# A change to a kernel

A Trainium2 kernel in Tile. Each change is traced through the code before it is run; then its result is given, and at the end why.

## The inputs

From the reference program:

~~~python
D_MODEL = 2048
BATCH = 1
SEQ = 256
DEPTH = 2
N_A_LAYERS = DEPTH // 2
N_B_LAYERS = DEPTH - N_A_LAYERS
MEM_LEN = 256
MEM_HEADS = 4
MEM_HEAD_DIM = 128
MEM_WIDTH = MEM_HEADS * MEM_HEAD_DIM
MIX_WIDTH = D_MODEL
POOL_WIDTH = MIX_WIDTH - MEM_WIDTH
POOL_WINDOWS = (2, 4, 8, 16)
N_POOL_GROUPS = len(POOL_WINDOWS)
POOL_GROUP = POOL_WIDTH // N_POOL_GROUPS
DIFF_HEAD_DIM = 64
DIFF_V_DIM = 2 * DIFF_HEAD_DIM
DIFF_HEADS = POOL_WIDTH // DIFF_V_DIM
DIFF_QK_WIDTH = DIFF_HEADS * DIFF_HEAD_DIM
DIFF_V_WIDTH = DIFF_HEADS * DIFF_V_DIM
KV_WIDTH = 2 * DIFF_QK_WIDTH + DIFF_V_WIDTH
ROPE_THETA = 500000.0
ROPE_DIM = DIFF_HEAD_DIM // 4
D_FF = 4 * D_MODEL
Q_BLOCK = 128
EPS = 1e-6
NEG_INF = -1e30
kernel_name = 'yoco_pool_diffattn_memory_hybrid'
_drawn_inputs = setup_inputs
def setup_inputs(seed: int = 0) -> dict:
    key = jax.random.key(seed)
    ks = jax.random.split(key, 20)
    f32 = jnp.float32
    def nrm(k, shape, scale):
        return jax.random.normal(k, shape, f32) * scale
    def gain(k, shape, noise=0.02):
        return 1.0 + noise * jax.random.normal(k, shape, f32)
    return {
        'x': nrm(ks[0], (BATCH, SEQ, D_MODEL), 1.0),
        'mem': nrm(ks[1], (BATCH, MEM_LEN, D_MODEL), 1.0),
        'mix_norm': gain(ks[2], (DEPTH, D_MODEL)),
        'w_in': nrm(ks[3], (DEPTH, D_MODEL, MIX_WIDTH), D_MODEL ** -0.5),
        'w_out': nrm(ks[4], (DEPTH, MIX_WIDTH, D_MODEL), 0.5 * MIX_WIDTH ** -0.5),
        'mem_norm': gain(ks[5], (DEPTH, D_MODEL)),
        'w_mem_kv': nrm(ks[6], (DEPTH, D_MODEL, 2 * MEM_WIDTH), D_MODEL ** -0.5),
        'mem_q_norm': gain(ks[7], (DEPTH, MEM_HEAD_DIM)),
        'mem_k_norm': gain(ks[8], (DEPTH, MEM_HEAD_DIM)),
        'ffn_norm': gain(ks[9], (DEPTH, D_MODEL)),
        'w_ff1': nrm(ks[10], (DEPTH, D_MODEL, D_FF), D_MODEL ** -0.5),
        'w_ff2': nrm(ks[11], (DEPTH, D_FF, D_MODEL), 0.5 * D_FF ** -0.5),
        'pool_w': nrm(ks[12], (N_A_LAYERS, N_POOL_GROUPS, POOL_GROUP, POOL_GROUP), POOL_GROUP ** -0.5),
        'pool_scale': gain(ks[13], (N_A_LAYERS, POOL_WIDTH), 0.1),
        'kv_norm': gain(ks[14], (D_MODEL,)),
        'w_kv': nrm(ks[15], (D_MODEL, KV_WIDTH), D_MODEL ** -0.5),
        'k_norm': gain(ks[16], (DIFF_HEAD_DIM,)),
        'q_norm': gain(ks[17], (N_B_LAYERS, DIFF_HEAD_DIM)),
        'diff_lambda': nrm(ks[18], (N_B_LAYERS, 4, DIFF_HEAD_DIM), 0.1),
        'subln_norm': gain(ks[19], (N_B_LAYERS, DIFF_V_DIM)),
    }
def setup_inputs(seed=0):
    import zlib
    import numpy as np
    out = dict(_drawn_inputs(seed))
    spreads = {}
    factors = {'mix_norm': 6.318,
     'mem_norm': 8.0,
     'mem_q_norm': 8.0,
     'mem_k_norm': 8.0,
     'ffn_norm': 3.539,
     'kv_norm': 8.0,
     'k_norm': 8.0,
     'q_norm': 8.0,
     'subln_norm': 8.0}
    for name, (base, spread) in spreads.items():
        noise = np.random.default_rng([zlib.crc32(name.encode()), seed]).standard_normal(out[name].shape)
        drawn = base * np.exp(spread * noise) if base else spread * noise
        out[name] = __import__('jax').numpy.asarray(drawn.astype(out[name].dtype))
    for name, factor in factors.items():
        out[name] = (out[name] * factor).astype(out[name].dtype)
    return out
~~~

## The kernel

This version passes the check below. Parts that the changes do not touch are left out, as marked.

~~~python
import math
from contextlib import ExitStack
import numpy as np
import concourse.bass as bass
import concourse.tile as tile
from concourse import mybir
from concourse._compat import with_exitstack
F32 = mybir.dt.float32
F32R = mybir.dt.float32r
BF16 = mybir.dt.bfloat16
AF = mybir.ActivationFunctionType
ALU = mybir.AluOpType
AX = mybir.AxisListType
PSUM = bass.MemoryType.PSUM
P = 128
T = 256
NK = 16
HEADS = 12
EPS = 1e-6
LAM_INIT = 0.8 - 0.6 * math.exp(-0.3)
NH = 725
NBLK = 5796
# ... lines 23 to 32 stand in the diff
    def __init__(self, nc, wst, wpool):
        self.nc, self.wst, self.wpool = nc, wst, wpool
        self.order = []
        self.pos = 0
        self.loaded = 0
        self.raw = {}
        self.split = {}
        self.done = 0
    def load(self, upto):
        while self.loaded < min(upto, NH):
# ... lines 43 to 49 stand in the diff
        nq = NBLK // 4
        while self.done < min(q + 1 + self.AHEAD, nq):
            i = self.done
            self.load(i // 2 + 3)
            src = self.raw[i // 2][:, (i % 2) * 512 : (i % 2) * 512 + 512]
            hi = self.wpool.tile([P, 512], F32R, tag="hi", bufs=5, name=f"hi{i}")
            lo = self.wpool.tile([P, 512], F32R, tag="lo", bufs=5, name=f"lo{i}")
            self.nc.scalar.copy(hi, src)
            self.nc.vector.tensor_sub(lo, src, hi.bitcast(F32))
            self.split[i] = (hi, lo)
            if i % 2:
                del self.raw[i // 2]
            self.done += 1
    def block(self, what):
        q, j = divmod(self.pos, 4)
        self.fill(q)
        self.order.append(what)
        self.pos += 1
        hi, lo = self.split[q]
        s = slice(j * P, j * P + P)
        if j == 3:
            del self.split[q]
        return hi[:, s], lo[:, s]
    def wide(self, what):
        q, j = divmod(self.pos, 4)
        assert j == 0
        self.fill(q)
        self.order.append(what)
# ... lines 78 to 84 stand in the diff
    wp = ctx.enter_context(tc.tile_pool(name="wp", bufs=1))
    tp = ctx.enter_context(tc.tile_pool(name="tp", bufs=1))
    pp = ctx.enter_context(tc.tile_pool(name="pp", bufs=1, space=PSUM))
    nc.scalar.preload_act_table_set("natural_log_exp_and_others")
    feed = Feed(nc, wst, wp)
    pend = {}
    now = [0]
    def at(d, fn):
        pend.setdefault(now[0] + d, []).append(fn)
    def tick():
        now[0] += 1
        for fn in pend.pop(now[0], []):
            fn()
# ... lines 98 to 104 stand in the diff
    def stt(out, a, s, b, op0, op1, **kw):
# ... lines 106 to 118 stand in the diff
    ones_b = cp.tile([P, P], F32, name="ones_b")
    eps = cp.tile([P, 1], F32, name="eps")
    lnc = cp.tile([P, 1], F32, name="lnc")
    nc.vector.memset(ones_d, 1.0 / 2048)
    nc.vector.memset(eps, EPS)
    nc.vector.memset(lnc, LNC)
    nc.gpsimd.memset(ones_h, 1.0 / 128)
    nc.gpsimd.memset(ones_b, 0.0)
    nc.gpsimd.memset(ones_b[0:64, 0:64], 1.0 / 64)
    nc.gpsimd.memset(ones_b[64:128, 64:128], 1.0 / 64)
    def gcol(c):
        return param[:, c : c + 1]
    def rsqrt(out, mean):
        l = vt("rs_l")
        nc.scalar.activation(l, mean, AF.Ln, bias=eps)
        h = vt("rs_h")
        nc.scalar.activation(h, l, AF.Exp, bias=lnc, scale=-0.5)
        t = vt("rs_t")
        nc.scalar.activation(t, h, AF.Square)
# ... lines 138 to 143 stand in the diff
        nc.scalar.activation(dst[:, 0:T], src, AF.Copy, scale=g)
        stt(dst[:, T : 2 * T], src, g, dst[:, 0:T].bitcast(F32), ALU.mult, ALU.subtract)
    def split_plain(dst, src):
        nc.scalar.copy(dst[:, 0:T], src)
        nc.vector.tensor_sub(dst[:, T : 2 * T], src, dst[:, 0:T].bitcast(F32))
    def a_part(ps, w, l, n, ks, xs, first=True, last=True):
        for i, k in enumerate(ks):
            hi, lo = feed.block((w, l, k, n, 1))
            nc.tensor.matmul(ps, hi, xs[:, k, :], start=first and i == 0, stop=False)
            nc.tensor.matmul(
                ps[:, T : 2 * T], lo, xs[:, k, 0:T], start=False, stop=last and i == len(ks) - 1
            )
            if feed.pos % 4 == 0:
                tick()
    def c_tile(ps, w, l, n, ks, xs):
        for i, k in enumerate(ks):
            hi, lo = feed.block((w, l, k, n, 1))
            nc.tensor.matmul(ps[:, 0:T], hi, xs[:, k, 0:T], start=i == 0, stop=False)
            nc.tensor.matmul(ps[:, 0:T], hi, xs[:, k, T : 2 * T], start=False, stop=False)
# ... lines 163 to 187 stand in the diff
    def columns(name, bc):
        t = pp.tile([P, 512], F32, tag="t", bufs=1, name="tc_" + name)
        for i in range(2):
# ... lines 191 to 198 stand in the diff
        nc.scalar.activation(sq, raw, AF.Square)
        def stats():
            st = stat("st_mn")
            nc.tensor.matmul(st, ones_h, sq, start=True, stop=True)
# ... lines 203 to 222 stand in the diff
        def turn():
            t4 = pp.tile([P, 2, T], F32, tag="t", bufs=1, name="mt")
            for mb in range(2):
                for t in range(2):
                    nc.tensor.transpose(
                        t4[:, mb, t * P : t * P + P], e[:, t, mb * P : mb * P + P], ident
                    )
            nc.scalar.copy(pT, t4)
        def pv():
            o = pp.tile([P, T], F32, tag="o", bufs=1, name="mo")
            for mb in range(2):
# ... lines 234 to 260 stand in the diff
        def up(q):
            z = sp.tile([P, NK, 512], F32R, tag=sz[q % 2], name=f"z{l}_{q}")
            zs[q] = z
            for i in range(NK):
# ... lines 265 to 279 stand in the diff
            for n in range(NK):
                ps = mmt("ff2")
                for i in range(NK):
                    hi, lo = feed.block(("w_ff2", l, q * NK + i, n, 1))
                    nc.tensor.matmul(ps, hi, z[:, i, :], start=i == 0, stop=False)
                    nc.tensor.matmul(
                        ps[:, T : 2 * T], lo, z[:, i, 0:T], start=False, stop=i == NK - 1
                    )
                    if feed.pos % 4 == 0:
                        tick()
                resid_add(ps, n)
                if done:
                    done(n)
# ... lines 293 to 300 left out
    big = sp.tile([P, 6144], F32, tag="big", name="big0")
# ... lines 302 to 306 left out
    mk = big[:, 3264:4288].rearrange("p (h t) -> p h t", h=4)
    ebuf = [
        big[:, 4288 + i * 512 : 4800 + i * 512].rearrange("p (a t) -> p a t", a=2) for i in range(2)
    ]
    pTb = big[:, 5312:5824].rearrange("p (a t) -> p a t", a=2)
    for u in ups:
# ... lines 313 to 376 stand in the diff
        up = ups[g % 2]
# ... lines 378 to 384 stand in the diff
            d = 1 << s
            lo = 2 * d - 1
            nxt = sbs[s % 2]
            nc.vector.tensor_add(nxt[:, :, lo:], cur[:, :, lo:], cur[:, :, lo - d : 272 - d])
            cur = nxt
        res = sbs[(g + 1) % 2][:, :, 16:]
        stt(res, cur[:, :, 16:], 1.0 / w, up[:, :, 16:], ALU.mult, ALU.subtract)
        inv = const[:, C_INV : C_INV + w].unsqueeze(1).to_broadcast([P, 3, w])
        nc.vector.tensor_mul(res[:, :, 0:w], cur[:, :, 16 : 16 + w], inv)
# ... lines 394 to 402 stand in the diff
                nc.tensor.matmul(ps[:, 0:T], hi, x_i[:, 0:T], start=i == 0, stop=False)
                nc.tensor.matmul(ps[:, 0:T], hi, x_i[:, T : 2 * T], start=False, stop=False)
# ... lines 405 to 412 stand in the diff
    group_u(1)
# ... lines 414 to 428 stand in the diff
    down(lambda n: resid_done(n, [(x_kv, G_KV), (x_mx, G_MIX + 16)]))
    kv = sp.tile([P, 6144], F32, tag="big", name="big1")
    kT = kv[:, 0:3072].rearrange("p (c t) -> p c t", c=12)
    vv = kv[:, 3072:6144].rearrange("p (a d) -> p a d", a=2)
    def rope_tables(g, scale):
        tabs = []
        for i, c in enumerate((C_COS, C_SIN)):
            t = cp.tile([P, T], F32, tag=f"rope{i}", name=f"rope{i}")
            nc.vector.tensor_scalar(
                out=t, in0=const[:, c : c + T], scalar1=gcol(g + i), scalar2=scale,
                op0=ALU.mult, op1=ALU.mult,
            )
# ... lines 441 to 447 stand in the diff
        nc.scalar.activation(sq, raw, AF.Square)
        sh = vt("qk_sh")
        nc.vector.stream_shuffle(sh, raw, swap)
        t1 = vt("qk_t1")
        nc.gpsimd.tensor_mul(t1, raw, tabs[0])
        nc.vector.tensor_mul(sh, sh, tabs[1])
        t3 = vt("qk_t3")
        nc.vector.tensor_add(t3, t1, sh)
        def stats():
            st = stat("st_qk")
            nc.tensor.matmul(st, ones_b, sq, start=True, stop=True)
            y = vt("qk_y")
            rsqrt(y, st)
            nc.vector.tensor_mul(dst, t3, y)
        at(lag, stats)
    mems1 = sp.tile([P, NK, 512], F32R, tag="S0", name="mems1")
    def mem_again(p):
        t = wp.tile([P, 4, T], F32, tag="raw", bufs=3, name="memraw1")
        nc.sync.dma_start(t, memT[:, 4 * p : 4 * p + 4, :])
        for k in range(4):
            at(
                6 + 2 * k,
# ... lines 470 to 491 stand in the diff
    mqg1 = mem_gain(1)
# ... lines 493 to 499 stand in the diff
    for t in range(2):
        nc.scalar.activation(mv1[:, t, :], ps[t], AF.Copy, scale=mem_c[0][:, t : t + 1])
    e1b = [att[:, 2048 + i * 512 : 2560 + i * 512].rearrange("p (m t) -> p m t", m=2) for i in range(2)]
    e0b = [att[:, 3072 + i * 256 : 3328 + i * 256].rearrange("p (m t) -> p m t", m=2) for i in range(2)]
    ab = [att[:, 3584 + i * 384 : 3968 + i * 384] for i in range(2)]
    aTb = [att[:, 4352 + i * 384 : 4736 + i * 384] for i in range(2)]
# ... lines 506 to 533 stand in the diff
            for m, q in enumerate((q1, q2)):
                kk = kT[hh : hh + 64, 6 * m + j, :]
                nc.tensor.matmul(s1[:, m, :], q[hh : hh + 64, P:T], kk, start=True, stop=False)
                nc.tensor.matmul(s1[:, m, P:T], idb, mkb, start=False, stop=True)
            for m, q in enumerate((q1, q2)):
# ... lines 539 to 556 stand in the diff
                stt(dst, e[:, 0, :], zr[:, 2 * i : 2 * i + 1], e[:, 1, :], ALU.mult, ALU.add)
        def turn():
            t3 = pp.tile([P, 384], F32, tag="t", bufs=1, name="dt")
            for i in range(3):
# ... lines 561 to 624 stand in the diff
    c = np.zeros((P, NCST), np.float32)
    c[:, C_ID : C_ID + P] = np.eye(P)
    c[:, C_MASK : C_MASK + P] = np.where(np.arange(P)[None, :] > np.arange(P)[:, None], -1e30, 0.0)
    pos = np.arange(T, dtype=np.float32)
    inv = np.float32(500000.0) ** (-(np.arange(8, dtype=np.float32) * np.float32(2.0)) / np.float32(16.0))
    ang = (pos[:, None] * inv[None, :].astype(np.float32)).astype(np.float32)
    cos, sin = np.cos(ang).T, np.sin(ang).T
# ... lines 632 to 639 left out
def _params(a):
    p = np.zeros((P, NPAR), np.float32)
    for l in range(2):
        p[:, G_MIX + 16 * l : G_MIX + 16 * l + 16] = a["mix_norm"][l].reshape(16, P).T
        p[:, G_MEM + 16 * l : G_MEM + 16 * l + 16] = a["mem_norm"][l].reshape(16, P).T
        p[:, G_FFN + 16 * l : G_FFN + 16 * l + 16] = a["ffn_norm"][l].reshape(16, P).T
        p[:, G_MQ + l] = a["mem_q_norm"][l]
        p[:, G_MK + l] = a["mem_k_norm"][l]
    p[:, G_KV : G_KV + 16] = a["kv_norm"].reshape(16, P).T
    p[:, G_PS : G_PS + 12] = a["pool_scale"][0].reshape(12, P).T
    turn = np.arange(64)
    turn[0:8], turn[8:16] = np.arange(8, 16), np.arange(0, 8)
    for c, g in ((G_QN, a["q_norm"][0]), (G_KN, a["k_norm"])):
        for b in (0, 64):
# ... lines 654 to 660 stand in the diff
    from concourse.bass_utils import run_bass_kernel_spmd as _run
    a = {k: np.asarray(v) for k, v in inputs.items()}
    def chunks(v):
        return np.ascontiguousarray(v.reshape(T, NK, P).transpose(2, 1, 0))
    arrays = {
# ... lines 666 to 671 stand in the diff
    args = [
        nc.dram_tensor(n, v.shape, mybir.dt.from_np(v.dtype), kind="ExternalInput").ap()
        for n, v in arrays.items()
    ]
    args.append(nc.dram_tensor("in_w", (NH, P, 1024), F32, kind="ExternalInput").ap())
    args.append(nc.dram_tensor("out_y", (P, NK, T), F32, kind="ExternalOutput").ap())
    with tile.TileContext(nc) as tc:
        order = trunk(tc, *args)
    w = np.zeros((NH, P, 1024), np.float32)
    mats = {n: a[n] for n in ("w_in", "w_out", "w_mem_kv", "w_ff1", "w_ff2")}
# ... lines 682 to 693 left out
~~~

## The check

Each version is built for the chip and then run in the instruction-level simulator with its race detector on. The run must end, and the outputs must be finite and agree with the reference within bounds. A version can fail by a data race, a semaphore race, a deadlock, NaN or inf, wrong values, a read of memory that it has not written, or a refusal by the build. The simulator fills memory that was never written with NaN and refuses most reads of bytes that still belong to an earlier tile. Tile gives a tile its slot at its first write; tiles of one tag take their slots in the order in which the code first writes them, while other ready work may be reordered; a deadlock over slots is found when the kernel is built. The race detector takes semaphore waits and drains, with what follows from them, as order. Queue order serves between TensorE's matmuls and transposes, except in the row-tile case below; on another engine it does not order a compute instruction's write after an earlier compute instruction's read, whatever the distance. It also counts as data races, when nothing orders them, two engines on one PSUM bank and 32-partition quadrant, reads included; two matmuls from different row tiles of one tiling mode into one bank and quadrant; and two Pool instructions in which different Q7 cores both read or both write the same 16 partitions, the cores being counted from each operand's start partition. A wait on an engine's compute instruction covers its earlier compute instructions. Most reads of SBUF or PSUM bytes last written under another tensor's name are refused, padding included.

## Change 1, to the kernel above

~~~diff
--- before.py
+++ after.py
@@ -23,10 +23,11 @@
 CN = 0.5 ** (1.0 / 3.0)
 LNC = math.log(CN)
 G_MIX, G_MEM, G_FFN, G_KV = 0, 32, 64, 96
-G_PS, G_MQ, G_MK, G_QN, G_KN, G_SUB, G_LAM = 112, 124, 126, 128, 130, 132, 133
-NPAR = G_LAM + 256
+G_PS, G_MQ, G_MK, G_QN, G_KN, G_SUB = 112, 124, 126, 128, 130, 132
+NPAR = 133
 C_ID, C_MASK, C_COS, C_SIN, C_INV = 0, 128, 256, 512, 768
 NCST = 784
+NLAM = 256
 WIN = (2, 4, 8, 16)
 class Feed:
     AHEAD = 4
@@ -43,7 +44,10 @@
             h = self.loaded
             n = min(1024, (NBLK - 8 * h) * P)
             t = self.wpool.tile([P, 1024], F32, tag="raw", bufs=3, name=f"raw{h}")
-            self.nc.sync.dma_start(t[:, :n], self.wst[h, :, :n])
+            step = 512 if h == 0 else 1024
+            for c in range(0, n, step):
+                m = min(step, n - c)
+                self.nc.sync.dma_start(t[:, c : c + m], self.wst[h, :, c : c + m])
             self.raw[h] = t
             self.loaded += 1
     def fill(self, q):
@@ -78,7 +82,7 @@
         self.pos += 4
         return self.split.pop(q)
 @with_exitstack
-def trunk(ctx: ExitStack, tc: tile.TileContext, xT, memT, par, cst, wst, yT):
+def trunk(ctx: ExitStack, tc: tile.TileContext, xT, memT, par, lam, cst, wst, yT):
     nc = tc.nc
     cp = ctx.enter_context(tc.tile_pool(name="cp", bufs=1))
     sp = ctx.enter_context(tc.tile_pool(name="sp", bufs=1))
@@ -98,7 +102,7 @@
     def flush():
         while pend:
             tick()
-    def vt(name, bufs=12):
+    def vt(name, bufs=9):
         return tp.tile([P, T], F32, tag="v", bufs=bufs, name=name)
     def mmt(name):
         return pp.tile([P, 512], F32, tag="mm", bufs=3, name=name)
@@ -106,13 +110,22 @@
         nc.vector.scalar_tensor_tensor(out=out, in0=a, scalar=s, in1=b, op0=op0, op1=op1, **kw)
     param = cp.tile([P, NPAR], F32, name="param")
     const = cp.tile([P, NCST], F32, name="const")
-    nc.gpsimd.dma_start(param, par)
-    memraw = sp.tile([P, 2 * NK, T], F32, tag="S1", name="memraw")
-    for p in range(4):
-        nc.sync.dma_start(memraw[:, 4 * p : 4 * p + 4, :], memT[:, 4 * p : 4 * p + 4, :])
-        feed.load(min(p + 1, 3))
+    lamt = cp.tile([P, NLAM], F32, name="lamt")
+    memraw = sp.tile([P, NK, T], F32, tag="S1", name="memraw")
+    resid = cp.tile([P, NK, T], F32, name="resid")
+    nc.sync.dma_start(param, par)
+    def load_mem(k, n):
+        nc.sync.dma_start(memraw[:, k : k + n, :], memT[:, k : k + n, :])
+    def load_x(k, n):
+        nc.sync.dma_start(resid[:, k : k + n, :], xT[:, k : k + n, :])
+    load_mem(0, 1)
+    feed.load(1)
+    load_mem(1, 2)
+    feed.load(2)
+    load_mem(3, 2)
+    feed.load(3)
     nc.gpsimd.dma_start(const, cst)
-    resid = cp.tile([P, NK, T], F32, name="resid")
+    nc.gpsimd.dma_start(lamt, lam)
     ident = const[:, C_ID : C_ID + P]
     ones_d = cp.tile([P, P], F32, name="ones_d")
     ones_h = cp.tile([P, P], F32, name="ones_h")
@@ -138,6 +151,14 @@
         t2 = vt("rs_t2")
         stt(t2, mean, EPS, t, ALU.add, ALU.mult)
         stt(out, t2, 3.0 * CN * CN, h, ALU.subtract, ALU.mult, reverse0=True)
+    def rsqrt_cols(out, v):
+        n = v.shape[-1]
+        w = [tp.tile([P, 8], F32, tag="w8", bufs=8, name="rc")[:, :n] for _ in range(4)]
+        nc.scalar.activation(w[0], v, AF.Ln)
+        nc.scalar.activation(w[1], w[0], AF.Exp, bias=lnc, scale=-0.5)
+        nc.vector.tensor_mul(w[2], w[1], w[1])
+        nc.vector.tensor_mul(w[3], w[2], v)
+        stt(out, w[3], 3.0 * CN * CN, w[1], ALU.subtract, ALU.mult, reverse0=True)
     def stat(name):
         return pp.tile([P, T], F32, tag="st", bufs=1, name=name)
     def split_gain(dst, src, g):
@@ -163,25 +184,21 @@
             nc.tensor.matmul(ps[:, 0:T], lo, xs[:, k, 0:T], start=False, stop=i == len(ks) - 1)
             if feed.pos % 4 == 0:
                 tick()
+    def wide_step(ps, what, xs, k):
+        hi, lo = feed.wide(what)
+        for t in range(2):
+            xh = xs[:, k, t * P : t * P + P]
+            xl = xs[:, k, T + t * P : T + t * P + P]
+            nc.tensor.matmul(ps[t], xl, hi, start=k == 0, stop=False)
+            nc.tensor.matmul(ps[t], xh, hi, start=False, stop=False)
+            nc.tensor.matmul(ps[t], xh, lo, start=False, stop=k == NK - 1)
+        tick()
     def b_tile(ps, w, l, c, xs):
         for k in range(NK):
-            hi, lo = feed.wide((w, l, k, c, 4))
-            for t in range(2):
-                xh = xs[:, k, t * P : t * P + P]
-                xl = xs[:, k, T + t * P : T + t * P + P]
-                nc.tensor.matmul(ps[t], xh, hi, start=k == 0, stop=False)
-                nc.tensor.matmul(ps[t], xl, hi, start=False, stop=False)
-                nc.tensor.matmul(ps[t], xh, lo, start=False, stop=k == NK - 1)
-            tick()
-    def sum_squares_piece(src, scratch, out):
-        nc.scalar.activation(scratch, src, AF.Square)
-        nc.vector.tensor_reduce(
-            out=out, in_=scratch.rearrange("p k t -> p t k"), axis=AX.X, op=ALU.add
-        )
-    def rstd_from(name, parts):
+            wide_step(ps, (w, l, k, c, 4), xs, k)
+    def rstd_from(name):
         st = stat("st_" + name)
-        for i, a in enumerate(parts):
-            nc.tensor.matmul(st, ones_d, a, start=i == 0, stop=i == len(parts) - 1)
+        nc.tensor.matmul(st, ones_d, acc[name], start=True, stop=True)
         r = cp.tile([P, T], F32, tag="r_" + name, name="r_" + name)
         rsqrt(r, st)
         return r
@@ -191,8 +208,10 @@
             nc.tensor.transpose(t[:, i * P : i * P + P], bc[:, i * P : i * P + P], ident)
         col = cp.tile([P, 2], F32, tag="c_" + name, name="c_" + name)
         nc.vector.tensor_copy(col, t.rearrange("p (a b) -> p a b", b=P)[:, 0:2, 0])
-        return col
-    def mem_norm(src, r, gain, dst):
+        col2 = cp.tile([P, 2], F32, tag="d_" + name, name="d_" + name)
+        nc.vector.tensor_mul(col2, col, col)
+        return col, col2
+    def mem_norm(src, r, gain, dst, lag=2):
         raw = vt("mn_raw")
         nc.vector.tensor_mul(raw, src, r)
         sq = vt("mn_sq")
@@ -203,20 +222,39 @@
             y = vt("mn_y")
             rsqrt(y, st)
             stt(dst, raw, gain, y, ALU.mult, ALU.mult)
-        at(2, stats)
-    def mem_head(q, k, v, e, pT, out, lag):
+        at(lag, stats)
+    def mem_head(src, gq, cols, k, v, e, pT, out):
+        q = tp.tile([P, T], F32, tag="q", bufs=2, name="mq")
+        sq = vt("mq_sq")
+        nc.scalar.activation(q, src, AF.Copy, scale=gq)
+        nc.scalar.activation(sq, src, AF.Square)
+        y = tp.tile([P, 2], F32, tag="m2", bufs=12, name="mq_y")
+        def stats():
+            st = stat("st_mq")
+            for t in range(2):
+                nc.tensor.matmul(
+                    st[:, 2 * t : 2 * t + 2], sq[:, t * P : t * P + P], ones_h[:, 0:2],
+                    start=True, stop=True,
+                )
+            v2 = tp.tile([P, 2], F32, tag="m2", bufs=12, name="mq_v")
+            nc.vector.tensor_mul(v2, st[:, 0:4].rearrange("p (a b) -> p a b", b=2)[:, :, 0], cols[1])
+            nc.vector.tensor_scalar_add(v2, v2, EPS)
+            rsqrt_cols(y, v2)
+            nc.vector.tensor_mul(y, y, cols[0])
         def scores():
             s = pp.tile([P, 2, T], F32, tag="s", bufs=2, name="ms")
             for t in range(2):
                 nc.tensor.matmul(s[:, t, :], q[:, t * P : t * P + P], k, start=True, stop=True)
-            m = tp.tile([P, 2], F32, tag="m2", bufs=4, name="mm_max")
+            m = tp.tile([P, 2], F32, tag="m2", bufs=12, name="mm_max")
             nc.vector.tensor_reduce(out=m, in_=s, axis=AX.X, op=ALU.max, negate=True)
-            z = tp.tile([P, 2], F32, tag="m2", bufs=4, name="mm_sum")
+            nc.vector.tensor_mul(m, m, y)
+            z = tp.tile([P, 2], F32, tag="m2", bufs=12, name="mm_sum")
             for t in range(2):
                 nc.scalar.activation(
-                    e[:, t, :], s[:, t, :], AF.Exp, bias=m[:, t : t + 1], accum_out=z[:, t : t + 1]
+                    e[:, t, :], s[:, t, :], AF.Exp, bias=m[:, t : t + 1], scale=y[:, t : t + 1],
+                    accum_out=z[:, t : t + 1],
                 )
-            zr = tp.tile([P, 2], F32, tag="m2", bufs=4, name="mm_rec")
+            zr = tp.tile([P, 2], F32, tag="m2", bufs=12, name="mm_rec")
             nc.vector.reciprocal(zr, z)
             for t in range(2):
                 nc.vector.tensor_scalar_mul(e[:, t, :], e[:, t, :], zr[:, t : t + 1])
@@ -234,27 +272,33 @@
                 nc.tensor.matmul(o, v(mb), pT[:, mb, :], start=mb == 0, stop=mb == 1)
             nc.scalar.copy(out[:, 0:T], o)
             nc.vector.tensor_sub(out[:, T : 2 * T], o, out[:, 0:T].bitcast(F32))
-        at(lag, scores)
-        at(lag + 2, turn)
-        at(lag + 4, pv)
+        at(1, stats)
+        at(2, scores)
+        at(5, turn)
+        at(6, pv)
     def mem_gain(l):
         g = cp.tile([P, 1], F32, tag=f"mqg{l}", name=f"mqg{l}")
         nc.vector.tensor_scalar_mul(g, gcol(G_MQ + l), 128.0 ** -0.5)
         return g
     acc = {}
+    def add_square(key, src, first, act=False):
+        if first:
+            acc[key] = tp.tile([P, T], F32, tag="acc", bufs=2, name="acc")
+            nc.gpsimd.tensor_mul(acc[key], src, src)
+            return
+        sq = tp.tile([P, T], F32, tag="psq", bufs=3, name="psq")
+        if act:
+            nc.scalar.activation(sq, src, AF.Square)
+        else:
+            nc.gpsimd.tensor_mul(sq, src, src)
+        nc.gpsimd.tensor_add(acc[key], acc[key], sq)
     def resid_add(ps, n):
         nc.vector.tensor_add(resid[:, n, :], resid[:, n, :], ps[:, 0:T])
         nc.vector.tensor_add(resid[:, n, :], resid[:, n, :], ps[:, T : 2 * T])
     def resid_done(n, splits):
         for dst, g in splits:
             split_gain(dst[:, n, :], resid[:, n, :], gcol(g + n))
-        if n == 0:
-            acc[0] = tp.tile([P, T], F32, tag="acc", name="acc")
-            nc.gpsimd.tensor_mul(acc[0], resid[:, n, :], resid[:, n, :])
-        else:
-            sq = tp.tile([P, T], F32, tag="psq", bufs=2, name="psq")
-            nc.gpsimd.tensor_mul(sq, resid[:, n, :], resid[:, n, :])
-            nc.gpsimd.tensor_add(acc[0], acc[0], sq)
+        add_square("x", resid[:, n, :], n == 0)
     def ffn(l, xs, sz, last):
         zs = {}
         r = [None]
@@ -265,15 +309,15 @@
                 ps = mmt("ff1")
                 a_part(ps, "w_ff1", l, q * NK + i, range(NK), xs)
                 if r[0] is None:
-                    r[0] = rstd_from("x", [acc[0]])
+                    r[0] = rstd_from("x")
                 c = vt("ff_c")
                 nc.scalar.copy(c, ps[:, T : 2 * T])
                 y = vt("ff_y")
                 nc.vector.tensor_add(y, ps[:, 0:T], c)
                 stt(y, y, 0.0, r[0], ALU.max, ALU.mult)
-                nc.scalar.activation(z[:, i, 0:T], y, AF.Square)
                 z2 = vt("ff_z2")
-                nc.gpsimd.tensor_mul(z2, y, y)
+                nc.scalar.activation(z2, y, AF.Square)
+                nc.scalar.copy(z[:, i, 0:T], z2)
                 nc.vector.tensor_sub(z[:, i, T : 2 * T], z2, z[:, i, 0:T].bitcast(F32))
         def down(q, done):
             z = zs.pop(q)
@@ -313,64 +357,54 @@
         nc.vector.memset(u[:, :, 0:16], 0.0)
     mv = cp.tile([P, 2, 512], F32, name="mv")
     mems = sp.tile([P, NK, 512], F32R, tag="S0", name="mems0")
-    parts = []
-    for p in range(4):
-        for k in range(4 * p, 4 * p + 4):
-            split_gain(mems[:, k, :], memraw[:, k, :], gcol(G_MEM + k))
     xs = sp.tile([P, NK, 512], F32R, tag="S2", name="xs0")
-    mem_r = [None]
-    mem_c = [None]
-    def mem_stats():
-        for p in range(4):
-            a = vt("msq")
-            sum_squares_piece(
-                memraw[:, 4 * p : 4 * p + 4, :], memraw[:, NK + 4 * p : NK + 4 * p + 4, :], a
-            )
-            parts.append(a)
-    at(1, mem_stats)
-    xparts = []
-    def load_x(p):
-        nc.sync.dma_start(resid[:, 4 * p : 4 * p + 4, :], xT[:, 4 * p : 4 * p + 4, :])
-    def x_sq(p):
-        a = vt("xsq")
-        sum_squares_piece(
-            resid[:, 4 * p : 4 * p + 4, :], memraw[:, NK + 4 * p : NK + 4 * p + 4, :], a
-        )
-        xparts.append(a)
-    for p in range(4):
-        at(5 + 2 * p, lambda p=p: load_x(p))
-        at(16 + 3 * p, lambda p=p: x_sq(p))
-        for k in range(4 * p, 4 * p + 4):
-            at(
-                8 + 2 * p + k,
-                lambda k=k: split_gain(xs[:, k, :], resid[:, k, :], gcol(G_MIX + k)),
-            )
-    r_x = [None]
-    def x_stats():
-        r_x[0] = rstd_from("x", xparts)
-    at(27, x_stats)
+    def mem_chunk(k):
+        split_gain(mems[:, k, :], memraw[:, k, :], gcol(G_MEM + k))
+        add_square("mem", memraw[:, k, :], k == 0)
+    def x_chunk(k):
+        split_gain(xs[:, k, :], resid[:, k, :], gcol(G_MIX + k))
+        add_square("x", resid[:, k, :], k == 0, act=True)
+    mem_chunk(0)
+    kps = [mmt("mk0") for _ in range(3)] + [pp.tile([P, 512], F32, tag="o", bufs=1, name="mk0")]
+    vps = [pp.tile([P, 512], F32, tag="s", bufs=2, name="mv0") for _ in range(2)]
+    for k in range(NK):
+        if k + 1 < NK:
+            mem_chunk(k + 1)
+        if k % 2 == 0 and k + 5 < NK:
+            load_mem(k + 5, min(2, NK - k - 5))
+        if 2 <= k and k % 2 == 0:
+            load_x(k - 2, 2)
+        if k >= 6:
+            x_chunk(k - 6)
+        for n in range(4):
+            hi, lo = feed.block(("w_mem_kv", 0, k, n, 1))
+            ps = kps[n][:, 0:T]
+            nc.tensor.matmul(ps, hi, mems[:, k, 0:T], start=k == 0, stop=False)
+            nc.tensor.matmul(ps, hi, mems[:, k, T : 2 * T], start=False, stop=False)
+            nc.tensor.matmul(ps, lo, mems[:, k, 0:T], start=False, stop=k == NK - 1)
+        tick()
+        wide_step(vps, ("w_mem_kv", 0, k, 1, 4), mems, k)
+    load_x(14, 2)
+    for k in range(10, NK):
+        at(k - 9, lambda k=k: x_chunk(k))
+    mem_r = rstd_from("mem")
+    mem_c = columns("mem", mem_r)
     for n in range(4):
-        ps = mmt("mk0")
-        a_part_ps = ps
-        c_tile(ps, "w_mem_kv", 0, n, range(NK), mems)
-        if n == 0:
-            mem_r[0] = rstd_from("mem", parts)
-            mem_c[0] = columns("mem", mem_r[0])
-        mem_norm(ps[:, 0:T], mem_r[0], gcol(G_MK + 0), mk[:, n, :])
-    ps = [mmt("mv0a"), mmt("mv0b")]
-    b_tile(ps, "w_mem_kv", 0, 1, mems)
+        mem_norm(kps[n][:, 0:T], mem_r, gcol(G_MK + 0), mk[:, n, :], 2 + n)
     for t in range(2):
-        nc.scalar.activation(mv[:, t, :], ps[t], AF.Copy, scale=mem_c[0][:, t : t + 1])
+        nc.scalar.activation(mv[:, t, :], vps[t], AF.Copy, scale=mem_c[0][:, t : t + 1])
     cat = sp.tile([P, NK, 512], F32R, tag="S0", name="cat0")
     mqg0 = mem_gain(0)
+    r_x = c_x = None
     for h in range(4):
         ps = mmt("mq0")
         c_tile(ps, "w_in", 0, 12 + h, range(NK), xs)
-        q = tp.tile([P, T], F32, tag="q", bufs=2, name="mq")
-        mem_norm(ps[:, 0:T], r_x[0], mqg0, q)
+        if h == 0:
+            r_x = rstd_from("x")
+            c_x = columns("x", r_x)
         mem_head(
-            q, mk[:, h, :], lambda mb, h=h: mv[:, mb, h * P : h * P + P], ebuf[h % 2], pTb,
-            cat[:, 12 + h, :], 5,
+            ps[:, 0:T], mqg0, c_x, mk[:, h, :], lambda mb, h=h: mv[:, mb, h * P : h * P + P],
+            ebuf[h % 2], pTb, cat[:, 12 + h, :],
         )
     pooled = sp.tile([P, 12, 512], F32R, tag="S1", name="pooled")
     def group_u(g):
@@ -378,7 +412,7 @@
         for c in range(3):
             ps = mmt("u")
             c_tile(ps, "w_in", 0, 3 * g + c, range(NK), xs)
-            nc.vector.tensor_mul(up[:, c, 16:], ps[:, 0:T], r_x[0])
+            nc.vector.tensor_mul(up[:, c, 16:], ps[:, 0:T], r_x)
         w = WIN[g]
         cur = up
         for s in range(g + 1):
@@ -394,9 +428,9 @@
         nc.vector.tensor_sub(res[:, :, 0:w], res[:, :, 0:w], up[:, :, 16 : 16 + w])
         for c in range(3):
             split_plain(pooled[:, 3 * g + c, :], res[:, c, :])
-    def group_w(g):
+    def group_w(g, tag="mm"):
         for n in range(3):
-            ps = mmt("pw")
+            ps = pp.tile([P, 512], F32, tag=tag, bufs=2 if tag == "s" else 3, name="pw")
             for i in range(3):
                 hi, lo = feed.block(("pool_w", g, i, n, 1))
                 x_i = pooled[:, 3 * g + i, :]
@@ -405,8 +439,21 @@
                 nc.tensor.matmul(ps[:, 0:T], lo, x_i[:, 0:T], start=False, stop=i == 2)
                 if feed.pos % 4 == 0:
                     tick()
-            g_ps = gcol(G_PS + 3 * g + n)
-            split_gain(cat[:, 3 * g + n, :], ps[:, 0:T], g_ps)
+            split_gain(cat[:, 3 * g + n, :], ps[:, 0:T], gcol(G_PS + 3 * g + n))
+    def out_tiles(l, cat, ks, lead, fx, between):
+        first = [mmt("wo") for _ in range(3)]
+        for n in range(3):
+            a_part(first[n], "w_out", l, n, ks[:lead], cat, last=False)
+        between()
+        for n in range(NK):
+            if n < 3:
+                ps = first[n]
+                a_part(ps, "w_out", l, n, ks[lead:], cat, first=False)
+            else:
+                ps = mmt("wo")
+                a_part(ps, "w_out", l, n, ks, cat)
+            resid_add(ps, n)
+            resid_done(n, [(fx, G_FFN + 16 * l)])
     group_u(3)
     group_u(2)
     group_w(3)
@@ -414,15 +461,12 @@
     group_w(2)
     group_u(0)
     group_w(1)
-    group_w(0)
-    flush()
+    def last_group():
+        group_w(0, "s")
+        flush()
     fx = sp.tile([P, NK, 512], F32R, tag="S2", name="fx0")
     order0 = [9, 10, 11, 6, 7, 8, 3, 4, 5, 12, 13, 14, 15, 0, 1, 2]
-    for n in range(NK):
-        ps = mmt("wo0")
-        a_part(ps, "w_out", 0, n, order0, cat)
-        resid_add(ps, n)
-        resid_done(n, [(fx, G_FFN)])
+    out_tiles(0, cat, order0, 13, fx, last_group)
     down = ffn(0, fx, ("S1", "S0"), False)
     x_kv = sp.tile([P, NK, 512], F32R, tag="S2", name="x_kv")
     x_mx = sp.tile([P, NK, 512], F32R, tag="S1", name="x_mx")
@@ -441,7 +485,7 @@
             tabs.append(t)
         return tabs
     swap = [i + 8 for i in range(8)] + list(range(8)) + list(range(16, 32))
-    def qk_norm(src, r, tabs, dst, lag=2):
+    def k_norm(src, r, tabs, dst, lag=2):
         raw = tp.tile([P, T], F32, tag="raw2", bufs=3, name="qk_raw")
         nc.vector.tensor_mul(raw, src, r)
         sq = vt("qk_sq")
@@ -470,22 +514,22 @@
                 lambda k=k: split_gain(mems1[:, 4 * p + k, :], t[:, k, :], gcol(G_MEM + 16 + 4 * p + k)),
             )
     for p in range(4):
-        at(4 + 8 * p, lambda p=p: mem_again(p))
+        at(46 + 9 * p, lambda p=p: mem_again(p))
     r1 = None
     ktab = rope_tables(G_KN, 1.0)
     for n in range(12):
         ps = mmt("k1")
         c_tile(ps, "w_kv", 0, n, range(NK), x_kv)
         if r1 is None:
-            r1 = rstd_from("x", [acc[0]])
-            col1 = columns("x", r1)
-        qk_norm(ps[:, 0:T], r1, ktab, kT[:, n, :])
+            r1 = rstd_from("x")
+            c1 = columns("x", r1)
+        k_norm(ps[:, 0:T], r1, ktab, kT[:, n, :])
     for c in range(3):
         ps = [mmt("v1a"), mmt("v1b")]
         b_tile(ps, "w_kv", 0, 3 + c, x_kv)
         for t in range(2):
             nc.scalar.activation(
-                vv[:, t, 512 * c : 512 * c + 512], ps[t], AF.Copy, scale=col1[:, t : t + 1]
+                vv[:, t, 512 * c : 512 * c + 512], ps[t], AF.Copy, scale=c1[0][:, t : t + 1]
             )
     att = sp.tile([P, 8192], F32, tag="S2", name="att")
     mk1 = att[:, 0:1024].rearrange("p (h t) -> p h t", h=4)
@@ -493,7 +537,7 @@
     for n in range(4):
         ps = mmt("mk1")
         c_tile(ps, "w_mem_kv", 1, n, range(NK), mems1)
-        mem_norm(ps[:, 0:T], mem_r[0], gcol(G_MK + 1), mk1[:, n, :])
+        mem_norm(ps[:, 0:T], mem_r, gcol(G_MK + 1), mk1[:, n, :])
     ps = [mmt("mv1a"), mmt("mv1b")]
     b_tile(ps, "w_mem_kv", 1, 1, mems1)
     mv1 = att[:, 1024:2048].rearrange("p (a d) -> p a d", a=2)
@@ -506,28 +550,63 @@
     pT1 = att[:, 5120:5632].rearrange("p (a t) -> p a t", a=2)
     qb = [att[:, 5632 + i * 256 : 5888 + i * 256] for i in range(6)]
     em1 = [att[:, 7168 + i * 512 : 7680 + i * 512].rearrange("p (a t) -> p a t", a=2) for i in range(2)]
-    lp = param[:, G_LAM : G_LAM + 256].rearrange("p (a d) -> p a d", a=4)
-    ld = tp.tile([P, 2], F32, tag="m2", bufs=4, name="ld")
+    lp = lamt.rearrange("p (a d) -> p a d", a=4)
+    ld = tp.tile([P, 2], F32, tag="m2", bufs=12, name="ld")
     for i in range(2):
         lt = vt("lt")
         nc.vector.tensor_mul(lt[:, 0:64], lp[:, 2 * i, :], lp[:, 2 * i + 1, :])
         nc.vector.tensor_reduce(out=ld[:, i : i + 1], in_=lt[:, 0:64], axis=AX.X, op=ALU.add)
-    le = tp.tile([P, 2], F32, tag="m2", bufs=4, name="le")
+    le = tp.tile([P, 2], F32, tag="m2", bufs=12, name="le")
     nc.scalar.activation(le, ld, AF.Exp)
     nlam = cp.tile([P, 1], F32, name="nlam")
     nc.vector.tensor_sub(nlam, le[:, 1:2], le[:, 0:1])
     nc.vector.tensor_scalar_add(nlam, nlam, -LAM_INIT)
     gsub = cp.tile([P, 1], F32, name="gsub")
     nc.vector.tensor_scalar_mul(gsub, gcol(G_SUB), 1.0 - LAM_INIT)
+    ones_p = cp.tile([P, 2], F32, name="ones_p")
+    nc.vector.tensor_copy(ones_p, ones_b[:, 0:P:64])
     idb = cp.tile([P, P], BF16, name="idb")
     nc.vector.tensor_copy(idb, ident)
     mkb = cp.tile([P, P], BF16, name="mkb")
     nc.vector.tensor_copy(mkb, const[:, C_MASK : C_MASK + P])
     cat1 = sp.tile([P, NK, 512], F32R, tag="S0", name="cat1")
-    def diff_head(h, q1, q2, lag):
+    def q_rope(src, dst, sq):
+        raw = tp.tile([P, T], F32, tag="raw2", bufs=3, name="q_raw")
+        nc.scalar.copy(raw, src)
+        nc.scalar.activation(sq, raw, AF.Square)
+        sh = vt("q_sh")
+        nc.vector.stream_shuffle(sh, raw, swap)
+        t1 = vt("q_t1")
+        nc.gpsimd.tensor_mul(t1, raw, qtab[0])
+        nc.vector.tensor_mul(sh, sh, qtab[1])
+        nc.vector.tensor_add(dst, t1, sh)
+    def pair_stats(sqs, y):
+        def go():
+            st = stat("st_q")
+            for t in range(2):
+                for m in range(2):
+                    c = 4 * t + 2 * m
+                    nc.tensor.matmul(
+                        st[:, c : c + 2], sqs[m][:, t * P : t * P + P], ones_p,
+                        start=True, stop=True,
+                    )
+            v = tp.tile([P, 8], F32, tag="w8", bufs=8, name="pv")
+            for t in range(2):
+                nc.vector.tensor_scalar(
+                    out=v[:, 4 * t : 4 * t + 4], in0=st[:, 4 * t : 4 * t + 4],
+                    scalar1=c1[1][:, t : t + 1], scalar2=EPS, op0=ALU.mult, op1=ALU.add,
+                )
+            rsqrt_cols(y, v)
+            for t in range(2):
+                nc.vector.tensor_scalar_mul(
+                    y[:, 4 * t : 4 * t + 4], y[:, 4 * t : 4 * t + 4], c1[0][:, t : t + 1]
+                )
+        return go
+    def diff_head(h, q1, q2, y, lag):
         hh = (h % 2) * 64
         j = h // 2
         e1, e0, a, aT = e1b[h % 2], e0b[h % 2], ab[h % 2], aTb[h % 2]
+        yh = y.rearrange("p (t m h) -> p t m h", t=2, m=2)[:, :, :, h % 2]
         def scores():
             s1 = pp.tile([P, 2, T], F32, tag="s", bufs=2, name="s1")
             s0 = pp.tile([P, 2, P], F32, tag="s", bufs=2, name="s0")
@@ -539,18 +618,20 @@
                 kk = kT[hh : hh + 64, 6 * m + j, 0:P]
                 nc.tensor.matmul(s0[:, m, :], q[hh : hh + 64, 0:P], kk, start=True, stop=False)
                 nc.tensor.matmul(s0[:, m, :], idb, mkb, start=False, stop=True)
-            mx = tp.tile([P, 4], F32, tag="m4", bufs=4, name="mx")
-            z = tp.tile([P, 4], F32, tag="m4", bufs=4, name="z")
-            for i, s, e in ((0, s1, e1), (2, s0, e0)):
-                nc.vector.tensor_reduce(out=mx[:, i : i + 2], in_=s, axis=AX.X, op=ALU.max, negate=True)
+            mx = tp.tile([P, 4], F32, tag="m4", bufs=6, name="mx")
+            z = tp.tile([P, 4], F32, tag="m4", bufs=6, name="z")
+            for i, t, s, e in ((0, 1, s1, e1), (2, 0, s0, e0)):
+                mi = mx[:, i : i + 2]
+                nc.vector.tensor_reduce(out=mi, in_=s, axis=AX.X, op=ALU.max, negate=True)
+                nc.vector.tensor_mul(mi, mi, yh[:, t, :])
                 for m in range(2):
                     nc.scalar.activation(
-                        e[:, m, :], s[:, m, :], AF.Exp,
-                        bias=mx[:, i + m : i + m + 1], accum_out=z[:, i + m : i + m + 1],
+                        e[:, m, :], s[:, m, :], AF.Exp, bias=mx[:, i + m : i + m + 1],
+                        scale=yh[:, t, m : m + 1], accum_out=z[:, i + m : i + m + 1],
                     )
-            zr = tp.tile([P, 4], F32, tag="m4", bufs=4, name="zr")
+            zr = tp.tile([P, 4], F32, tag="m4", bufs=6, name="zr")
             nc.vector.reciprocal(zr, z)
-            zl = tp.tile([P, 2], F32, tag="m2", bufs=4, name="zl")
+            zl = tp.tile([P, 2], F32, tag="m2", bufs=12, name="zl")
             nc.vector.tensor_scalar_mul(zl, zr.rearrange("p (i m) -> p i m", m=2)[:, :, 1], nlam)
             for i, e, dst in ((0, e1, a[:, P : P + T]), (1, e0, a[:, 0:P])):
                 nc.vector.tensor_scalar_mul(e[:, 1, :], e[:, 1, :], zl[:, i : i + 1])
@@ -561,64 +642,65 @@
                 nc.tensor.transpose(t3[:, i * P : i * P + P], a[:, i * P : i * P + P], ident)
             nc.scalar.copy(aT, t3)
         def pv():
-            o = pp.tile([P, T], F32, tag="o", bufs=1, name="do")
+            o = pp.tile([P, 2, P], F32, tag="o", bufs=1, name="do")
             hs = slice(h * P, h * P + P)
-            nc.tensor.matmul(o, vv[:, 0, hs], aT[:, 0:T], start=True, stop=False)
-            nc.tensor.matmul(o[:, P:T], vv[:, 1, hs], aT[:, T : T + P], start=False, stop=True)
-            osb = tp.tile([P, T], F32, tag="osb", bufs=2, name="osb")
+            nc.tensor.matmul(o[:, 0, :], aT[:, 0:P], vv[:, 0, hs], start=True, stop=True)
+            nc.tensor.matmul(o[:, 1, :], aT[:, P:T], vv[:, 0, hs], start=True, stop=False)
+            nc.tensor.matmul(o[:, 1, :], aT[:, T : T + P], vv[:, 1, hs], start=False, stop=True)
+            osb = tp.tile([P, 2, P], F32, tag="osb", bufs=2, name="osb")
             nc.vector.tensor_copy(osb, o)
-            sq = vt("o_sq")
-            nc.scalar.activation(sq, osb, AF.Square)
-            def stats():
-                st = stat("st_o")
-                nc.tensor.matmul(st, ones_h, sq, start=True, stop=True)
-                y = vt("o_y")
-                rsqrt(y, st)
-                f = vt("o_f")
-                stt(f, osb, gsub, y, ALU.mult, ALU.mult)
-                split_plain(cat1[:, h, :], f)
-            at(3, stats)
+            ss = tp.tile([P, 2], F32, tag="m2", bufs=12, name="o_ss")
+            junk = vt("o_sq")
+            for t in range(2):
+                nc.scalar.activation(
+                    junk[:, t * P : t * P + P], osb[:, t, :], AF.Square, accum_out=ss[:, t : t + 1]
+                )
+            v = tp.tile([P, 2], F32, tag="m2", bufs=12, name="o_v")
+            nc.vector.tensor_scalar(
+                out=v, in0=ss, scalar1=1.0 / P, scalar2=EPS, op0=ALU.mult, op1=ALU.add
+            )
+            yo = tp.tile([P, 2], F32, tag="m2", bufs=12, name="o_y")
+            rsqrt_cols(yo, v)
+            for t in range(2):
+                nc.vector.tensor_scalar_mul(osb[:, t, :], osb[:, t, :], yo[:, t : t + 1])
+            def back():
+                f = pp.tile([P, T], F32, tag="st", bufs=1, name="o_t")
+                for t in range(2):
+                    nc.tensor.transpose(f[:, t * P : t * P + P], osb[:, t, :], ident)
+                split_gain(cat1[:, h, :], f, gsub)
+            at(4, back)
         at(lag, scores)
         at(lag + 3, turn)
         at(lag + 4, pv)
     qtab = rope_tables(G_QN, 0.125)
-    nq = 0
     for j in range(6):
-        qs = []
+        qs, sqs = [], []
         for m in range(2):
             ps = mmt("q1")
             c_tile(ps, "w_in", 1, 6 * m + j, range(NK), x_mx)
-            q = qb[nq % 6]
-            nq += 1
-            qk_norm(ps[:, 0:T], r1, qtab, q)
+            q = qb[(2 * j + m) % 6]
+            sq = tp.tile([P, T], F32, tag="qsq", bufs=3, name="qsq")
+            q_rope(ps[:, 0:T], q, sq)
             qs.append(q)
-        diff_head(2 * j, qs[0], qs[1], 5)
-        diff_head(2 * j + 1, qs[0], qs[1], 9)
+            sqs.append(sq)
+        y = tp.tile([P, 8], F32, tag="y8", bufs=3, name="y8")
+        at(1, pair_stats(sqs, y))
+        diff_head(2 * j, qs[0], qs[1], y, 2)
+        diff_head(2 * j + 1, qs[0], qs[1], y, 5)
     for h in range(4):
         ps = mmt("mq1")
         c_tile(ps, "w_in", 1, 12 + h, range(NK), x_mx)
-        q = tp.tile([P, T], F32, tag="q", bufs=2, name="mq")
-        mem_norm(ps[:, 0:T], r1, mqg1, q)
         mem_head(
-            q, mk1[:, h, :], lambda mb, h=h: mv1[:, mb, h * P : h * P + P], em1[h % 2], pT1,
-            cat1[:, 12 + h, :], 5,
+            ps[:, 0:T], mqg1, c1, mk1[:, h, :], lambda mb, h=h: mv1[:, mb, h * P : h * P + P],
+            em1[h % 2], pT1, cat1[:, 12 + h, :],
         )
     fx1 = sp.tile([P, NK, 512], F32R, tag="S1", name="fx1")
-    lead = [mmt("wo1") for _ in range(3)]
-    for n in range(3):
-        a_part(lead[n], "w_out", 1, n, range(12), cat1, last=False)
-    flush()
-    for n in range(NK):
-        if n < 3:
-            ps = lead[n]
-            a_part(ps, "w_out", 1, n, range(12, 16), cat1, first=False)
-        else:
-            ps = mmt("wo1")
-            a_part(ps, "w_out", 1, n, range(NK), cat1)
-        resid_add(ps, n)
-        resid_done(n, [(fx1, G_FFN + 16)])
+    out_tiles(1, cat1, list(range(NK)), 12, fx1, flush)
     down = ffn(1, fx1, ("S2", "S0"), True)
-    down(lambda n: nc.gpsimd.dma_start(yT[:, n, :], resid[:, n, :]))
+    def store(n):
+        queue = nc.sync if n >= 13 else nc.gpsimd
+        queue.dma_start(yT[:, n, :], resid[:, n, :])
+    down(store)
     assert feed.pos == NBLK, feed.pos
     return feed.order
 def _constants():
@@ -654,7 +736,6 @@
             p[b : b + 64, c] = g
             p[b : b + 64, c + 1] = g[turn]
     p[:, G_SUB] = a["subln_norm"][0]
-    p[:, G_LAM:] = a["diff_lambda"][0].reshape(1, 256)
     return p
 def kernel(**inputs):
     import concourse.bacc as _bacc
@@ -666,6 +747,7 @@
         "in_x": chunks(a["x"][0]),
         "in_mem": chunks(a["mem"][0]),
         "in_par": _params(a),
+        "in_lam": np.ascontiguousarray(np.broadcast_to(a["diff_lambda"][0].reshape(1, NLAM), (P, NLAM))),
         "in_cst": _constants(),
     }
     nc = _bacc.Bacc("TRN2", target_bir_lowering=False, num_devices=1)
~~~

### Trace

1. Hunks in the diff's order.
- Constants: `NPAR = 133`, `NLAM = 256`; lambda leaves `param`.
- `load`: raw block 0 comes in two 512-column DMAs.
- `trunk` gains `lam`. `vt(name, bufs=9)` replaces 12 slots of tag "v".
- New `lamt`; `memraw` is [P,16,256] on S1; the loads are re-cut into `load_mem` and `load_x`.
- `rsqrt_cols` is new (tag w8, 8 slots). `wide_step` is split out of `b_tile`. `rstd_from` reads one accumulator.
- `columns` also returns the squares. `mem_norm` gains `lag`.
- `mem_head` normalises through columns (m2, 12 slots). `add_square` is new (acc 2, psq 3). The FFN square goes through `z2`.
- Prologue: k and v of memory are interleaved over 3 "mm", 1 "o" and 2 "s" banks; then four `mem_norm` calls with lags 2 to 5.
- `group_w` takes a tag; `out_tiles` is new; `mem_again` moves later.
- Layer 1: `q_rope`, `pair_stats`, `diff_head` with `y`; `pv` transposed, with `back`.
- Stores of the last tiles move to sync; `in_lam` is added on the host.

2. Space, in bytes per partition. sp: S0, S1, S2 at 32768 each plus big at 24576 gives 122880. wp: hi and lo 20480, raw 12288. tp: v 9216, q 2048, acc 2048, psq 3072, raw2 3072, qsq 3072, osb 2048, small tags 928 (w8 256, m2 384, m4 192, y8 96), so 25504. cp: param 544, const 3136, lamt 1024, resid 16384, three ones 1536, eps and lnc 64, mv 4096, r_ 2048, c_ and d_ 128, mqg 64, ropes 2048, nlam, gsub and ones_p 96, idb and mkb 512, so 31680. The total is 212832. The Trainium skill's SBUF page leaves about 208 KiB usable, 212992 bytes. It fits narrowly, provided the omitted lines add no tile.

3. PSUM banks: mm 3, "o" 1, "s" 2, "t" 1, "st" 1, eight in all. In the prologue `kps` takes three mm and "o", `vps` takes both "s". `rstd_from("mem")` needs "st" and `columns` needs "t", both free. In `out_tiles`, `first` holds the three mm banks while `group_w(0, "s")` uses "s"; no mm request occurs before `first` is drained. That part does not block.

4. Is each weight group in its bank opened once? `kps[n]` opens at k=0 with `start=k == 0` and closes on `lo` at k=15; the six open groups sit in six banks. In `wide_step` the xl·hi product now carries the start, and every product is still added once. The sum is unchanged.

5. Do the loads precede their uses? `load_mem(0,1)`, `(1,2)`, `(3,2)` cover 0 to 4. At k=0 it loads 5 and 6, at k=10 it loads 15 (min(2,1)=1). `mem_chunk(k+1)` at k=4 needs 5, which was traced at k=0. x pairs: k=2 loads 0 and 1; `x_chunk(0)` runs at k=6. At k=14 it loads 12 and 13, then `load_x(14, 2)`; chunks 10 to 15 run at ticks 1 to 6 later.

6. That last point needs a check against the first c_tile, which reads `xs[:, k, :]` for all k within 4 ticks. Its tick i comes after four blocks, k=4i-4 to 4i-1. Chunk 10 is written at tick 1, chunk 11 at tick 2, and k=8 to 11 is read after tick 2: both are written. k=12 to 15 is read after tick 3, which has written only chunk 12.

7. Correction to the tick rate: the prologue calls tick() once by itself and once inside `wide_step`, but these chunks are registered after the loop. c_tile's ticks come only from `if feed.pos % 4 == 0`, one per four blocks, so four ticks in the tile. Chunks 13, 14 and 15 are due at ticks 4, 5 and 6, while k=13, 14, 15 is read between ticks 3 and 4. Hence `xs[:, 13:16, :]` is read in code order before its only writers for h=0. Precisely, `at(k - 9, ...)` gives k=13 tick 4, k=14 tick 5, k=15 tick 6. These are reads of unwritten xs bytes, a fault when the program runs. `rstd_from("x")` at h=0 would likewise miss the squares of 14 and 15.

8. Does the build get that far? Tag "v" has nine slots. The four calls `mem_norm(kps[n][:, 0:T], mem_r, gcol(G_MK + 0), mk[:, n, :], 2 + n)` run with no tick between them. Each first-writes `raw` (`tensor_mul(raw, src, r)`) and `sq` (`activation(sq, raw, AF.Square)`). `raw` is held until `stt(dst, raw, gain, y, ...)` inside `stats`, `sq` until its matmul. The eight tiles are first-written before any stats tile of the tag.

9. stats for n=0, at tick 2. `nc.tensor.matmul(st, ones_h, sq, ...)` frees sq0. Seven stay: raw0 to raw3 and sq1 to sq3. `rs_l` makes 8, `rs_h` makes 9, and rs_l is then free. `rs_t` takes its slot: 9 again. `stt(t2, mean, EPS, t, ALU.add, ALU.mult)` first-writes `rs_t2` while `h` is needed by the following stt and `t` by this one: a tenth tile for nine slots.

10. Can anything release a slot first? raw0 waits for y, which comes after t2. sq1 to sq3 wait for their matmuls, each of which first-writes an "st" tile; that tag has `bufs=1`, and st0 is still to be read by the very stt that lacks a slot. raw1 to raw3 wait for later stats. Earlier v tiles, those of `rstd_from("mem")`, are already released and do not count. Tiles of one tag are first written in code order, so reordering cannot put rs_t2 ahead of sq1 to sq3. The cycle is closed: t2 needs a slot, the slot needs st, st needs t2. With 12 slots ten would fit; with 9 they do not.

11. Remaining places, briefly. `pair_stats` fires one tick after q_rope, before `scores` at 2. `diff_head` reads `y` at ticks 2 and 5, and y8 has three slots. cat1[11] is written at 5+4+4=13 ticks, with 16 ticks of memory tiles before `out_tiles`. `lamt` is written by its DMA before `lp`. `ones_p` takes columns 0 and 64 of `ones_b`. No other fault precedes the slot cycle.

12. Weighing: the slot cycle on "v" holds on every schedule and is met while the kernel is built, so it comes before the unwritten reads of xs chunks 13 to 15, which need a run. The space total fits narrowly. The forecast is a deadlock over slots found at build.

Verdict before the run: it deadlocks (chance of passing: 3 in 100).

### Result

The version deadlocked.

~~~text
DeadlockException: Deadlock detected!
Tile rope0_13241 (needed by I-13242, InstTensorScalarPtr from kernel.py::481) is waiting for a slot of tag 'rope0' (without tag= or offset=, a tile's tag is its name) of pool 'cp' (bufs=1); all of that tag's slots are held by rope0_10974.
Tile rope1_13243 (needed by I-13244, InstTensorScalarPtr from kernel.py::481) is waiting for a slot of tag 'rope1' (without tag= or offset=, a tile's tag is its name) of pool 'cp' (bufs=1); all of that tag's slots are held by rope1_10976.
Tile st_mn_842 (needed by I-843, InstMatmult from kernel.py::221) is waiting for a slot of tag 'st' of pool 'pp' (bufs=1); all of that tag's slots are held by st_mn_806.
Tile rs_t2_815 (needed by I-816, InstTensorScalarPtr from kernel.py::110) is waiting for a slot of tag 'v' of pool 'tp' (bufs=9); all of that tag's slots are held by mn_raw_740, mn_raw_744, mn_raw_748, mn_raw_752, mn_sq_746, mn_sq_750, mn_sq_754, rs_h_811, rs_t_813.
Tile mq0_1153 (needed by I-1160, InstMatmult from kernel.py::182) is waiting for a slot of tag 'mm' of pool 'pp' (bufs=3); all of that tag's slots are held by mq0_1039, mq0_761, mq0_913.
Tile mq_1148 (needed by I-1150, InstActivation from kernel.py::229) is waiting for a slot of tag 'q' of pool 'tp' (bufs=2); all of that tag's slots are held by mq_1034, mq_908.
Tile hi49_1194 (needed by I-1196, InstTensorCopy from kernel.py::61) is waiting for a slot of tag 'hi' of pool 'wp' (bufs=5); all of that tag's slots are held by hi44_1042, hi45_1080, hi46_1116, hi47_1132, hi48_1156.
Tile raw27_1228 (needed by I-1229, InstDMACopy from kernel.py::50) is waiting for a slot of tag 'raw' of pool 'wp' (bufs=3); all of that tag's slots are held by raw24_1040, raw25_1114, raw26_1154.
If the tiles on a line above must be live at the same time, raise bufs= for their tag or give some of them another tag.
  line 760, in kernel: with tile.TileContext(nc) as tc:
~~~

## Trying a fix

Steps 8 to 10 found it: `rs_t2_815` needs a "v" slot, `bufs=9`; `st_mn_842` waits on `st_mn_806`. A repair can start fewer norms at once; staggering them costs no space. Step 7's late chunks 13 to 15 are mended too.

~~~diff
--- before.py
+++ after.py
@@ -387,9 +387,10 @@
     load_x(14, 2)
     for k in range(10, NK):
-        at(k - 9, lambda k=k: x_chunk(k))
+        at((k - 8) // 2, lambda k=k: x_chunk(k))
     mem_r = rstd_from("mem")
     mem_c = columns("mem", mem_r)
     for n in range(4):
-        mem_norm(kps[n][:, 0:T], mem_r, gcol(G_MK + 0), mk[:, n, :], 2 + n)
+        norm = lambda n=n: mem_norm(kps[n][:, 0:T], mem_r, gcol(G_MK + 0), mk[:, n, :])
+        at(n, norm) if n else norm()
     for t in range(2):
         nc.scalar.activation(mv[:, t, :], vps[t], AF.Copy, scale=mem_c[0][:, t : t + 1])
~~~

Norm n now starts at tick n and its stats still run at tick n + 2, so the first stats hold `raw0`, `raw1`, `sq1` and three temporaries, six of nine slots. The mm banks come free by tick 2, "o" by tick 3. Chunks 10 to 15 are written by tick 3, before k=12 is read and before `rstd_from("x")`. The risks left are the narrow margin of space and a hidden fault in the rewritten layer 1. Chance of passing: 82 in 100.

The patched version passed the check.

The run confirms that both edits together pass; the patched version was not run on a chip. The patch cures the slot cycle: fewer norms are open at once, and each stats body keeps its tick. The tightest point is not the first stats body but the second: at tick 3 norm 3 starts before it, so `raw1` to `raw3`, `sq2`, `sq3` and three temporaries hold eight of the nine slots. Staggering is not the only possible repair, but one more "v" slot takes 1024 bytes, and the sum of step 2 leaves less than that. It gives up the early start of norms 1 to 3, so their banks stay held up to three ticks longer. No run tested the edit for the xs chunks alone, so the need for it rests on the code.

## Why change 1 failed

The check's text gives the rule: a tile gets its slot at its first write, and tiles of one tag are first written in code order, so no later tile of that tag can overtake one that waits. Before the change a `c_tile` with four ticks stood between two `mem_norm` calls and the lag was 2, so one call's tiles were gone before the next call, and the tag had 12 slots.

The second fault, which no run reached, has its own rule: a read that stands in the code before the only write of its bytes gets no order from Tile that would put the write first. The simulator fills such bytes with NaN.

On a chip. The build stops while the instructions are being ordered, so no program exists and nothing reaches a chip.

The trace in hindsight. The forecast was right. Steps 8 to 10 decided it, and their list of nine holders is the message's list.

The space sum of step 2, 212832 bytes, recounts correctly. It rested on left-out lines, and neither the build that reached slot ordering nor the patched version's build refused it.

The second fault of steps 6 and 7 stands in the failing code but was hidden by the build error. In the patched version `at((k - 8) // 2, ...)` writes chunks 10 to 15 in pairs at ticks 1 to 3. The first `c_tile` reads chunks 12 to 15 after tick 3, and `rstd_from("x")` comes after that tile.

To carry over. Where a change removes the ticks between calls that defer work, or cuts the slots of their shared tag, then for each deferred body add the tiles that the pending calls hold when it runs to the peak of that body. If the sum exceeds the slots, check whether any slot can be freed without that body finishing.
